# A change to a kernel

A Trainium2 kernel in raw Bass. Each change is traced through the code before it is run; then its result is given, and at the end why.

## The inputs

From the reference program:

~~~python
D_MODEL = 1024
BATCH = 1
SEQ = 512
DEPTH = 2
DEC_BATCH = 8
DEC_SEQ = 4
PAST_LEN = 256
PAGE_SIZE = 128
N_A = DEPTH // 2
N_B = DEPTH - N_A
RWKV_HEAD = 64
RWKV_H = D_MODEL // RWKV_HEAD
LORA_DECAY = 64
LORA_A = 64
LORA_V = 32
LORA_G = 160
GN_EPS = 64e-5
N_HEADS = 16
HEAD_DIM = 64
N_KV = 4
GROUP = N_HEADS // N_KV
CMP_STRIDE = 16
CMP_LEN = 2 * CMP_STRIDE
CMP_HID = 2 * HEAD_DIM
SEL_BLOCK = 64
N_SEL = 16
WINDOW = 512
Q_BLOCK = 64
QROW_BUDGET = 256
D_FF = 2816
RMS_EPS = 1e-6
NEG_INF = -1e30
FORCED_SCORE = 1e4
kernel_name = 'yoco_rwkv7_nsa_macaron_step'
RWKV_PARAMS = ('rw_mu', 'rw_w_rkv', 'rw_w0', 'rw_w1', 'rw_w2', 'rw_a0', 'rw_a1', 'rw_a2',
               'rw_g1', 'rw_g2', 'rw_k_k', 'rw_k_a', 'rw_r_k', 'rw_lnx_w', 'rw_lnx_b', 'rw_w_o')
~~~

The reference program's inputs, by name, type and shape:

~~~text
x_prompt: float32 [1, 512, 1024]
x_sample: float32 [8, 4, 1024]
cache_cs: float32 [20, 128, 4, 4, 64]
cache_win: float32 [8, 256, 2, 4, 64]
state_shift: float32 [1, 8, 1024]
state_wkv: float32 [1, 8, 16, 64, 64]
page_table: int32 [8, 2]
norm_g: float32 [2, 3, 1024]
ffn_w_in: float32 [2, 2, 1024, 5632]
ffn_w_out: float32 [2, 2, 2816, 1024]
rw_mu: float32 [1, 6, 1024]
rw_w_rkv: float32 [1, 3, 1024, 1024]
rw_w0: float32 [1, 1024]
rw_w1: float32 [1, 1024, 64]
rw_w2: float32 [1, 64, 1024]
rw_a0: float32 [1, 1024]
rw_a1: float32 [1, 1024, 64]
rw_a2: float32 [1, 64, 1024]
rw_g1: float32 [1, 1024, 160]
rw_g2: float32 [1, 160, 1024]
rw_k_k: float32 [1, 1024]
rw_k_a: float32 [1, 1024]
rw_r_k: float32 [1, 16, 64]
rw_lnx_w: float32 [1, 1024]
rw_lnx_b: float32 [1, 1024]
rw_w_o: float32 [1, 1024, 1024]
rw_v0: float32 [0, 1024]
rw_v1: float32 [0, 1024, 32]
rw_v2: float32 [0, 32, 1024]
kv_norm_g: float32 [1024]
kv_w: float32 [1024, 1536]
cmp_pos: float32 [2, 32, 64]
cmp_w1: float32 [2, 2048, 128]
cmp_w2: float32 [2, 128, 64]
b_w_in: float32 [1, 1024, 1072]
b_w_o: float32 [1, 1024, 1024]
final_g: float32 [1024]
~~~

## The kernel

This version passes the check below. Parts that the changes do not touch are left out, as marked.

~~~python
import math
from contextlib import ExitStack
import numpy as np
import concourse.bass as bass
from concourse import mybir
F32 = mybir.dt.float32
F32R = mybir.dt.float32r
I32 = mybir.dt.int32
ALU = mybir.AluOpType
ACT = mybir.ActivationFunctionType
AX = mybir.AxisListType.X
P = 128
D = 1024
DT = D // P
SEQ, DEC_B, DEC_T = 512, 8, 4
TOK = SEQ + DEC_B * DEC_T
HALF = TOK // 2
DFF = 2816
FT = DFF // P
FT_IN = (6, 6, 6, 4)
# ... lines 21 to 30 left out
SLOT = DT * TOK
RAW = 2 * D
EV = DT + 1
# ... lines 34 to 36 left out
WH = 6 * SLOT
WL = WH + 2 * RAW
FFN_END = WL + 2 * RAW
XR = 3 * SLOT
QTR = 4 * P
# ... lines 42 to 56 left out
ARENA = 10 * SLOT
# ... lines 58 to 73 left out
STAGES, IN_SLOTS, _k, _ks, _n = {}, {}, 0, 0, 0
def _stages(*stages):
    global _k, _ks, _n
    for name, pairs, split in stages:
        STAGES[name] = (_k, pairs, _ks if split else None)
        IN_SLOTS[name] = _n
# ... lines 80 to 93 left out
def end_of(name):
    return STAGES[name][0] + STAGES[name][1]
# ... lines 96 to 138 left out
    own = t // DEC_T == s // DEC_T
# ... lines 140 to 178 left out
        self.engine, self.sem, self.n = engine, sem, 0
    def do(self, instruction):
        instruction.then_inc(self.sem, 1)
        self.n += 1
        return self.n
    def wait(self, n=None):
        self.engine.wait_ge(self.sem, self.n if n is None else n)
def program(nc, I, O):
    with ExitStack() as ctx:
        def sb(name, shape, dt=F32):
            return ctx.enter_context(nc.sbuf_tensor(name, shape, dt))
        def sem(name):
            return ctx.enter_context(nc.semaphore(name))
        base = -(-nc.sbuf_base // 32) * 32
        arena = sb("arena", [P, ARENA])
        raw = sb("raw", [P, 2, RAW])
# ... lines 195 to 203 left out
        ring_h, ring_l = split_at("ring_h", WH, 7 * QTR), split_at("ring_l", WL, 7 * QTR)
        wh, wl = split_at("wh", WH, 2, RAW), split_at("wl", WL, 2, RAW)
        const = sb("const", [P, C_ALL])
        sg = sb("sg", [P, 2, TOK])
# ... lines 208 to 210 left out
        rr = sb("rr", [P, TOK])
# ... lines 212 to 216 left out
        pst = ctx.enter_context(nc.psum_tensor("banks", [P, 8, 512], F32))
        def ar(off, *shape, p0=0, p1=P):
# ... lines 219 to 226 left out
            elif len(shape) == 4:
                v = v.rearrange("p (a b c d) -> p a b c d", a=shape[0], b=shape[1], c=shape[2])
            return v
# ... lines 230 to 243 stand in the diff
            if f % 2:
                return 2 * j + part
            return [(x, p) for n in range(5) for x, p in ((n, 0), (n - 1, 1)) if 0 <= x < 4].index((j, part))
        def stage_waits(engine, f, j):
            if j >= len(XSTG[f]):
                engine.wait_ge(xop_split, 8 * f + order_of(f, j - len(XSTG[f]), 1) + 1)
# ... lines 250 to 256 left out
        def halves(ap):
            return ap.rearrange("p (h c) -> p h c", h=2)
# ... lines 259 to 311 left out
        landed = [sem("slot0_landed"), sem("slot1_landed")]
        multiplied = [sem("slot0_multiplied"), sem("slot1_multiplied")]
        taken = [sem("set0_taken"), sem("set1_taken")]
        w_hi = [sem("slot0_high"), sem("slot1_high")]
        w_split = [sem("slot0_split"), sem("slot1_split")]
        gate_done = [sem("gate0_done"), sem("gate1_done")]
# ... lines 318 to 324 stand in the diff
        acc_step, xh_done, xn_split, rr_ready = sem("acc_step"), sem("xh_done"), sem("xn_split"), sem("rr_ready")
        gate_scaled = [sem("gate0_scaled"), sem("gate1_scaled")]
# ... lines 327 to 371 left out
        def _(sp):
            def stream(name, src):
                k0, n, _ = STAGES[name]
                with sp.Fori(0, n) as i:
                    for s in range(2):
                        sp.wait_ge(multiplied[s], i + k0)
                        sp.dma_start(raw[:, s, :], src[bass.ds(2 * i + s, 1)].rearrange("o p c -> p (o c)"))\
                            .then_inc(landed[s], 16)
# ... lines 380 to 409 stand in the diff
                for c in "ABCD":
                    a = tiles_before(f"in{c}{f}")
                    stream_split(f"in{c}{f}", I["w_in"][f, a:a + FT_IN["ABCD".index(c)]],
                                 after=after if c == "A" else None)
                    stream_split(f"out{c}{f}", I["w_out"][f], a * P)
            for part in range(4):
                sp.dma_start(hT[:, 2 * part:2 * part + 2], I["x"][:, 2 * part:2 * part + 2])\
                    .then_inc(x_in[part], 16)
# ... lines 418 to 436 left out
        def _(pe):
# ... lines 438 to 441 left out
            def take_split(s, k, ks):
                pe.wait_ge(w_split[s], ks + 1)
                pe.wait_ge(taken[s], k)
            def norm(n, bank=0):
                if n == 0:
                    pe.wait_ge(const_in, 16)
                pe.wait_ge(acc_step, EV * (n + 1))
                for half in range(2):
                    last = mm(pst[:, bank + half, 0:HALF], ones, acc[:, half * HALF:(half + 1) * HALF],
                              start=True, stop=True)
                last.then_inc(sum_done, 1)
# ... lines 453 to 469 left out
            def split_stage(name, ah, al, ready=None, n=None):
                k0, pairs, ks = STAGES[name]
# ... lines 472 to 483 left out
            def eighth(bank, quarter, f, b, js, start, stop):
                for j in js:
                    w = slice((4 * quarter + j) * P, (4 * quarter + j + 1) * P)
                    xh_j, xl_j = xop_h[f][j][:, b, :], xop_l[f][j][:, b, :]
                    for wt, x, first, last in ((ring_h, xh_j, start and j == 0, False), (ring_h, xl_j, False, False),
# ... lines 489 to 534 stand in the diff
            def out_stage(name):
                k0, pairs, ks = STAGES[name]
                f, tiles, hidden = int(name[-1]), FT_IN["ABCD".index(name[3])], hidden_before(name)
                def tile(s, ft):
                    return times(4 * s, s, ft, hh[f][:, ft, :], hl[f][:, ft, :], ft == 0, ft == tiles - 1)
                for x in range(2):
                    pe.wait_ge(hid_done[x], hidden + tiles // 2 - 1)
# ... lines 542 to 1053 left out
        def _(act):
            def split(name, i, s):
                k0, _, ks = STAGES[name]
                cols = cols_of(name)
                act.wait_ge(landed[s], (i + k0) * 16 + 16)
                act.wait_ge(multiplied[s], i + k0)
                act.activation(wh[:, s, 0:cols], raw[:, s, 0:cols], ACT.Copy).then_inc(w_hi[s], 1)
            def pipeline(name, finish, following=None, after=None, begun=False, unroll=False):
                pairs = STAGES[name][1]
                def pair(i, begun=False):
                    if not begun:
                        split(name, i, 1)
                    finish(i, 0)
                    split(name, i + 1, 0)
                    finish(i, 1)
                if begun:
                    pair(0, True)
                if unroll:
                    for i in range(1 if begun else 0, pairs - 1):
                        pair(i)
                else:
                    with act.Fori(1 if begun else 0, pairs - 1) as i:
                        pair(i)
                split(name, pairs - 1, 1)
                finish(pairs - 1, 0)
                if following:
                    following()
# ... lines 1081 to 1102 stand in the diff
                act.activation(wh[:, s, 0:cols_of(name)], raw[:, s, 0:cols_of(name)], ACT.Copy).then_inc(w_hi[s], 1)
            def high(q, t, dst):
                act.activation(dst[:, t, :], hT[:, t, :], ACT.Copy, scale=par(q, t)).then_inc(xh_done, 1)
            def operands(f, q, j):
                stage_waits(act, f, j)
                x = staged(f, j)
                for t, out in ((2 * j, x[:, 0:8:7, :]), (2 * j + 1, x[:, 1:3, :])):
                    act.activation(out, halves(hT[:, t, :]), ACT.Copy, scale=par(q, t)).then_inc(xg_done, 1)
                act.wait_ge(xg_done, 8 * f + 2 * j + 2)
                act.activation(xop_h[f][j][:, 0:3, :], x[:, 0:3, :], ACT.Copy).then_inc(xop_hi, 1)
            def operand_sums(f, j):
                act.wait_ge(xt_done, 4 * f + j + 1)
                act.activation(xop_h[f][j][:, 3:7, :], staged(f, j)[:, 3:7, :], ACT.Copy).then_inc(xop_hi, 1)
# ... lines 1116 to 1127 left out
            def operands_of(name, n, f, q):
                k0 = STAGES[name][0]
                def finish(i, s):
                    j = 2 * i + s
                    act.wait_ge(taken[s], i + k0 + 1)
# ... lines 1133 to 1135 left out
                    operand_sums(f, j)
                return finish
            def norm(n, bank=0):
# ... lines 1139 to 1144 stand in the diff
                def tail(t):
                    s = t % 2
                    act.wait_ge(hid_ready[s], hidden + t // 2 + 1)
# ... lines 1148 to 1181 stand in the diff
                for x, c in enumerate("ABCD"):
                    out, k = f"out{c}{f}", end_of(f"out{c}{f}")
                    in_stage(f"in{c}{f}", out, before if c == "A" else None)
                    if c == "D":
# ... lines 1186 to 1194 stand in the diff
                act.wait_ge(filled[b], seen[b])
# ... lines 1196 to 1201 left out
            for j in range(4):
# ... lines 1203 to 1213 stand in the diff
            ffn(0, 1, before=0)
            norm(1)
            for n, (fn, out) in enumerate(((ACT.Tanh, sg[0:64, 0, :]), (ACT.Copy, sg[0:64, 1, :]),
# ... lines 1217 to 1221 left out
                act.activation(halves(out), pst[0:m, 2 * n:2 * n + 2, 0:HALF], fn).then_inc(lora_act, 1)
# ... lines 1223 to 1230 left out
            k0, pairs, _ = STAGES["v"]
# ... lines 1232 to 1308 left out
            act.activation(halves(gn_rows), empty(0)[32:48, :, 0:HALF], ACT.Sqrt, bias=eps[32:48, 1:2],
                           scale=1.0 / HD).then_inc(emptied[0], 1)
            act.wait_ge(wkv_out, 32)
# ... lines 1312 to 1320 stand in the diff
            for n in range(2 * pairs):
                s = n % 2
                act.wait_ge(multiplied[s], k0 + n // 2 + 1)
                for m in range(2):
                    ins = act.activation(halves(kvT[:, 2 * n + m, :]), bank2(4 * s + 2 * m), ACT.Copy)
                ins.then_inc(taken[s], 1)
# ... lines 1327 to 1355 left out
            for n in range(10):
# ... lines 1357 to 1361 left out
                    dst, m = v_new[:, n - 8, :], 32
# ... lines 1363 to 1375 stand in the diff
                if n == 1:
                    norm(4, 4)
# ... lines 1378 to 1435 left out
            split("bo", 0, 0)
            act.wait_ge(o_taken, DT + 4)
# ... lines 1438 to 1445 stand in the diff
        def _(dve):
            own = Steps(dve, dve_step)
            do = own.do
            def split(name, i, s):
                ks = STAGES[name][2]
                cols = cols_of(name)
                dve.wait_ge(w_hi[s], i + ks + 1)
                dve.tensor_tensor(wl[:, s, 0:cols], raw[:, s, 0:cols], wh[:, s, 0:cols].bitcast(F32), ALU.subtract)\
                   .then_inc(w_split[s], 1)
            def pipeline(name, finish, following=None, after=None, begun=False, unroll=False):
                pairs = STAGES[name][1]
                def pair(i, begun=False):
                    if not begun:
                        split(name, i, 1)
                    finish(i, 0)
                    split(name, i + 1, 0)
                    finish(i, 1)
                if begun:
                    pair(0, True)
                if unroll:
                    for i in range(1 if begun else 0, pairs - 1):
                        pair(i)
                else:
                    with dve.Fori(1 if begun else 0, pairs - 1) as i:
                        pair(i)
                split(name, pairs - 1, 1)
                finish(pairs - 1, 0)
                if following:
                    following()
# ... lines 1475 to 1492 stand in the diff
                dve.tensor_tensor(xop_l[f][j][:, c, :], staged(f, j)[:, c, :],
                                  xop_h[f][j][:, c, :].bitcast(F32), ALU.subtract).then_inc(xop_split, 1)
            def clear(n):
                if n:
                    dve.wait_ge(sum_done, n)
                dve.memset(acc[:], 0.0).then_inc(acc_step, 1)
# ... lines 1499 to 1511 left out
            def norm(n, q, last=False):
                inverse_root(n)
                for ft in range(DT):
                    ins = dve.scalar_tensor_tensor(out=xn[:, ft, :], in0=hT[:, ft, :], scalar=par(q, ft),
                                                   in1=rr[:], op0=ALU.mult, op1=ALU.mult)
                    if last:
                        ins.then_inc(y_done, 1)
                if not last:
                    ins.then_inc(xn_done, 1)
            def in_stage(name, out, before=None):
                f, slots = int(name[-1]), 2 * STAGES[name][1]
                k0, hidden = STAGES[name][0], hidden_before(name)
                def tail(t):
                    s = t % 2
                    dve.wait_ge(hid_hi[s], hidden + t // 2 + 1)
                    dve.tensor_tensor(hl[f][:, t, :], sg[:, s, :], hh[f][:, t, :].bitcast(F32), ALU.subtract)\
# ... lines 1528 to 1564 stand in the diff
                    out, rooted = f"out{c}{f}", 16 * f + 4 * x
                    in_stage(f"in{c}{f}", out, before if c == "A" else None)
                    if c == "D":
                        clear(n)
                        pipeline(out, add(out, 1, 0.5, n, scaled, rooted=rooted), following, begun=True,
# ... lines 1570 to 1577 stand in the diff
                    dve.wait_ge(multiplied[s], i + (k0 + 1))
# ... lines 1579 to 1616 left out
            do(dve.tensor_scalar(const[:, C_PAR + 21 * 8:C_PAR + 22 * 8],
                                 const[:, C_PAR + Q_KA * 8:C_PAR + Q_KA * 8 + 8], -1.0, 1.0, ALU.mult, ALU.add))
# ... lines 1619 to 1630 stand in the diff
            ffn(0, 1, before=lambda: inverse_root(0))
# ... lines 1632 to 1815 left out
            for ft in range(DT):
# ... lines 1817 to 1819 left out
                dve.tensor_tensor(halves(t_r[:, ft, :]), halves(t_r[:, ft, :]), buf, ALU.mult)\
                   .then_inc(emptied[b], 1)
            clear(2)
# ... lines 1823 to 1832 stand in the diff
            ffn(1, 3, before=second_root)
            norm(3, Q_KVN)
# ... lines 1835 to 1845 left out
            dve.wait_ge(vt_ev, 10)
# ... lines 1847 to 1860 stand in the diff
                s = n % 2
                if n + 1 < 2 * pairs:
# ... lines 1863 to 1866 left out
                dve.wait_ge(multiplied[s], k0 + n // 2 + 1)
# ... lines 1868 to 1987 left out
            for ft in range(DT):
                dve.wait_ge(oh_done, ft + 1)
# ... lines 1990 to 1997 stand in the diff
        def _(pool):
            own = Steps(pool, pool_step)
            def operand_sums(f, j):
                x = staged(f, j)
                b11, b21, b22, t1, t2, t3, t4, b12 = (x[:, n, :] for n in range(8))
                pool.wait_ge(xg_done, 8 * f + 2 * j + 1)
                pool.tensor_tensor(t1, b12, b11, ALU.subtract).then_inc(t_step, 1)
                pool.wait_ge(xg_done, 8 * f + 2 * j + 2)
                pool.wait_ge(t_step, 8 * f + 2 * j + 1)
                pool.tensor_tensor(t2, b22, t1, ALU.subtract).then_inc(t_step, 1)
                pool.tensor_tensor(t3, b22, b12, ALU.subtract)
                pool.wait_ge(t_step, 8 * f + 2 * j + 2)
                pool.tensor_tensor(t4, b21, t2, ALU.subtract).then_inc(xt_done, 1)
            def weight_sums(name):
# ... lines 2012 to 2031 stand in the diff
                operand_sums(0, j)
            weight_sums("inA0")
# ... lines 2034 to 2039 left out
                .then_inc(win_out, 16)
# ... lines 2041 to 2047 stand in the diff
            pool.wait_ge(shifts_done, 1)
# ... lines 2049 to 2067 left out
            for ft in range(DT):
# ... lines 2069 to 2073 left out
                                             UU[0:32, o:o + 64].unsqueeze(1).to_broadcast([32, DEC_B, HD]), seq,
                                             ALU.mult)
                ins.then_inc(um_u_ready, 1)
            pool.wait_ge(wkv_ready, DT)
            pool.dma_start(O["s_wkv"], s0T).then_inc(wkv_out, 16)
            for j in range(4):
# ... lines 2080 to 2086 stand in the diff
            pool.wait_ge(multiplied[0], k)
            pool.wait_ge(multiplied[1], k)
# ... lines 2089 to 2112 left out
            pool.wait_ge(taken[1], k)
# ... lines 2114 to 2119 left out
            pool.wait_ge(vt_ev, 10)
            for b in range(DEC_B):
                pool.dma_start(O["s_winv"][b, PAST - DEC_T:PAST, :], v_new[DEC_T * b:DEC_T * b + DEC_T, 1, :])\
                    .then_inc(win_out, 16)
            for j in range(4):
# ... lines 2125 to 2131 stand in the diff
            pool.wait_ge(multiplied[1], k)
            pool.dma_start(wgt, I["w_gate"]).then_inc(gate_w_in, 16)
            pool.wait_ge(rr_ready, 5)
            pool.memset(sg[:].rearrange("p a b -> p (a b)")[:, 0:1024], 0.0).then_inc(qbd_zero, 1)
# ... lines 2136 to 2146 left out
            for S in range(PAIRS):
# ... lines 2148 to 2162 left out
                        .then_inc(caches_in, 16)
                if S == DEC_B * NPG:
                    sample_gates()
            pool.dma_start(vwin_c, I["win_v"].rearrange("b (g p) c -> p (b g) c", g=NPG)).then_inc(vwin_in, 16)
            for j in range(4):
                operand_sums(3, j)
            for c in "ABCD":
                weight_sums(f"in{c}3")
def tiles_of(w, group):
    k, n = w.shape[-2:]
    lead = w.shape[:-2]
# ... lines 2174 to 2232 left out
    for name, shape in _OUTS.items():
# ... lines 2234 to 2249 left out
~~~

## The check

Each version is built for the chip and then run in the instruction-level simulator with its race detector on. The run must end, and the outputs must be finite and agree with the reference within bounds. A version can fail by a data race, a semaphore race, a deadlock, NaN or inf, wrong values, a read of memory that it has not written, or a refusal by the build. The simulator fills memory that was never written with NaN and refuses most reads of bytes that still belong to an earlier tile.

## Change 1, to the kernel above

~~~diff
--- before.py
+++ after.py
@@ -230,14 +230,17 @@
         hT, xn = ar(H0, DT, TOK), ar(XN, DT, TOK)
         sums_w = ar(SUMS, 4 * QTR)
         up = [ar(WH + 7 * QTR, HALF), ar(WL + 7 * QTR, HALF)]
+        up_both = arena[:, WH + 7 * QTR:WH + 7 * QTR + 4 * RAW].rearrange("p (h c) -> p h c", h=2)[:, :, 0:HALF]
         def raw_part(s, g, half):
             return raw[:, s, :].rearrange("p (g j h c) -> p g h j c", g=2, h=2, c=P)[:, g, half]
         def quarters(ap):
-            n = ap.shape[1] // QTR
-            return ap.rearrange("p (j c) -> p j c", c=P) if n == 1 else ap.rearrange("p (h j c) -> p h j c", h=n, c=P)
-        RAW_PARTS = ((slice(0, 2 * QTR),
-                      lambda s: raw[:, s, 0:D].rearrange("p (j h c) -> p h j c", h=2, c=P)),
-                     (slice(2 * QTR, 3 * QTR), lambda s: raw_part(s, 1, 1)))
+            return ap.rearrange("p (j c) -> p j c", c=P)
+        def weight_part(s, e):
+            return {0: lambda: raw_part(s, 0, 0), 3: lambda: raw_part(s, 0, 1), 5: lambda: raw_part(s, 1, 1)}.get(
+                e, lambda: quarters(sums_w[:, QTR * SUM_AT[e]:QTR * (SUM_AT[e] + 1)]))()
+        SUM_AT = {1: 0, 2: 1, 4: 2, 6: 3}
+        def ring_part(ring, e):
+            return quarters(ring[:, QTR * e:QTR * (e + 1)])
         def staged(f, j):
             return ar(XSTG[f][j % len(XSTG[f])], 8, HALF)
         def order_of(f, j, part):
@@ -318,7 +321,8 @@
         hid_hi = [sem("hidden0_high"), sem("hidden1_high")]
         hid_done = [sem("hidden0_done"), sem("hidden1_done")]
         eighth_done, snap, up_done = sem("eighth_done"), sem("snap"), sem("up_done")
-        sums, sums_hi, sums_split = sem("sums"), sem("sums_high"), sem("sums_split")
+        pool_sums, dve_sums, part_hi, part_split = (
+            sem("pool_sums"), sem("dve_sums"), sem("part_high"), sem("part_split"))
         hid_ready = [sem("hidden0_ready"), sem("hidden1_ready")]
         xg_done, xt_done, xop_hi, xop_split = sem("xg_done"), sem("xt_done"), sem("xop_high"), sem("xop_split")
         t_step = sem("t_step")
@@ -380,30 +384,19 @@
             def stream_split(name, src, c0=0, after=None, free=None):
                 k0, n, ks = STAGES[name]
                 cols = cols_of(name)
-                slots, is_in = IN_SLOTS[name], name.startswith("in")
-                alone = after or free or is_in
                 def one(i, s):
                     sp.wait_ge(w_split[s], i + ks)
-                    if is_in and slots + 2 * i:
-                        sp.wait_ge(sums, 4 * i + 2 * (slots + s) - 2)
-                    elif not is_in:
-                        sp.wait_ge(sums, 2 * (slots + s) - 2)
                     sp.dma_start(raw[:, s, 0:cols],
                                  src[bass.ds(2 * i + s, 1)].rearrange("o p c -> p (o c)")[:, c0:c0 + cols])\
                         .then_inc(landed[s], 16)
-                if alone:
+                if after or free:
                     for s in range(2):
                         if after:
                             sp.wait_ge(multiplied[s], end_of(after))
-                        elif free and s == 1:
+                        elif s == 1:
                             free()
                         one(0, s)
-                if is_in:
-                    for i in range(1, n):
-                        for s in range(2):
-                            one(i, s)
-                    return
-                with sp.Fori(1 if alone else 0, n) as i:
+                with sp.Fori(1 if after or free else 0, n) as i:
                     for s in range(2):
                         one(i, s)
             def stream_ffn(f, after=None):
@@ -489,46 +482,68 @@
                                                (ring_l, xh_j, False, stop and j == 3)):
                         ins = mm(pst[:, bank, 0:HALF], wt[:, w], x, start=first, stop=last, skip_group_check=True)
                 return ins
-            def in_slot(name, i, s, fresh=False, n=None):
+            def in_slot(name, i, s, fresh=False, n=None, opens=False):
                 f = int(name[-1])
                 k0, _, ks = STAGES[name]
                 slot = IN_SLOTS[name] + s
-                x_bank, y_bank, w_bank, z_bank = range(4 * s, 4 * s + 4)
-                take_split(s, i + k0, i + ks)
+                x_bank, w_bank, y_bank, z_bank = range(4 * s, 4 * s + 4)
+                def part(e):
+                    pe.wait_ge(part_split, i * 12 + (6 * slot + min(e, 5) + 1))
+                def snapped(x):
+                    pe.wait_ge(snap, i * 8 + (4 * slot + x))
+                pe.wait_ge(taken[s], i + k0)
                 if s == 1 and n is not None:
                     pe.wait_ge(root_done, n + 1)
+                part(0)
+                if opens:
+                    pe.wait_ge(xop_split, 8 * f + 1)
+                    for bank in (y_bank, z_bank):
+                        eighth(bank, 0, f, 0, [0], True, True)
                 if fresh:
                     for j in range(3):
                         pe.wait_ge(xop_split, 8 * f + order_of(f, j, 0) + 1)
-                        eighth(y_bank, 1, f, 1, [j], True, True)
                         eighth(x_bank, 0, f, 0, [j], True, True)
+                    part(1)
+                    for j in range(3):
                         pe.wait_ge(xop_split, 8 * f + order_of(f, j, 1) + 1)
-                        eighth(w_bank, 2, f, 6, [j], True, True)
+                        eighth(w_bank, 1, f, 5, [j], True, True)
                     pe.wait_ge(xop_split, 8 * f + order_of(f, 3, 0) + 1)
-                    eighth(y_bank, 1, f, 1, [3], True, True)
                     eighth(x_bank, 0, f, 0, [3], True, True).then_inc(eighth_done, 1)
-                    pe.wait_ge(xop_split, 8 * f + 8)
-                    eighth(w_bank, 2, f, 6, [3], True, True).then_inc(eighth_done, 1)
+                    part(3)
+                    snapped(1)
+                    eighth(y_bank, 3, f, 1, range(4), False, True)
+                    pe.wait_ge(xop_split, 8 * f + order_of(f, 3, 1) + 1)
+                    eighth(w_bank, 1, f, 5, [3], True, True).then_inc(eighth_done, 1)
+                    part(2)
+                    eighth(x_bank, 2, f, 4, range(4), False, True).then_inc(eighth_done, 1)
+                    if n is not None:
+                        norm(n, 4)
+                    snapped(3)
+                    part(4)
+                    eighth(x_bank, 4, f, 3, [0], False, True).then_inc(eighth_done, 1)
+                    eighth(x_bank, 4, f, 3, [1, 2, 3], False, True).then_inc(eighth_done, 1)
                 else:
-                    eighth(y_bank, 1, f, 1, range(4), True, True)
                     eighth(x_bank, 0, f, 0, range(4), True, True).then_inc(eighth_done, 1)
-                    eighth(w_bank, 2, f, 6, range(4), True, True).then_inc(eighth_done, 1)
-                pe.wait_ge(sums_split, i * 4 + (2 * slot + 1))
-                pe.wait_ge(snap, i * 8 + (4 * slot + 1))
-                eighth(x_bank, 3, f, 4, range(4), False, True).then_inc(eighth_done, 1)
-                if s == 0 and n is not None:
-                    norm(n, 4)
-                eighth(z_bank, 4, f, 3, range(4), True, True).then_inc(eighth_done, 1)
-                pe.wait_ge(snap, i * 8 + (4 * slot + 2))
-                eighth(x_bank, 5, f, 5, range(4), False, True).then_inc(eighth_done, 1)
-                pe.wait_ge(sums_split, i * 4 + (2 * slot + 2))
-                pe.wait_ge(snap, i * 8 + (4 * slot + 3))
+                    part(1)
+                    eighth(w_bank, 1, f, 5, range(4), True, True).then_inc(eighth_done, 1)
+                    part(2)
+                    snapped(1)
+                    eighth(x_bank, 2, f, 4, range(4), False, True).then_inc(eighth_done, 1)
+                    part(3)
+                    eighth(y_bank, 3, f, 1, range(4), False, True).then_inc(eighth_done, 1)
+                    part(4)
+                    snapped(3)
+                    eighth(x_bank, 4, f, 3, range(4), False, True).then_inc(eighth_done, 1)
+                pe.wait_ge(w_split[s], i + (ks + 1))
+                eighth(w_bank, 5, f, 6, range(4), False, True).then_inc(eighth_done, 1)
+                part(6)
+                snapped(4)
                 eighth(z_bank, 6, f, 2, range(4), False, True).then_inc(multiplied[s], 1)
             def in_stage(name, fresh=False, n=None):
                 pairs = STAGES[name][1]
                 if fresh:
                     for s in range(2):
-                        in_slot(name, 0, s, s == 0, n)
+                        in_slot(name, 0, s, s == 0, n, True)
                 with pe.Fori(1 if fresh else 0, pairs) as i:
                     for s in range(2):
                         in_slot(name, i, s)
@@ -1081,22 +1096,18 @@
                 finish(pairs - 1, 1)
                 if after:
                     after()
-            def weights_a(name, t, used=None):
-                k0, s = STAGES[name][0], t % 2
-                act.wait_ge(landed[s], (k0 + t // 2) * 16 + 16)
+            def weights(name, t, e, used=None):
+                k0, n, s = STAGES[name][0], IN_SLOTS[name] + t, t % 2
+                if e in (0, 3, 5):
+                    act.wait_ge(landed[s], (k0 + t // 2) * 16 + 16)
+                elif e in (1, 4):
+                    act.wait_ge(pool_sums, 2 * n + (1 if e == 1 else 2))
+                else:
+                    act.wait_ge(dve_sums, 2 * n + (1 if e == 2 else 2))
                 if used:
                     used()
-                for c, part in RAW_PARTS:
-                    ins = act.activation(quarters(ring_h[:, c]), part(s), ACT.Copy)
-                ins.then_inc(w_hi[s], 1)
-            def weights_s(name, t, used=lambda g: None):
-                n = IN_SLOTS[name] + t
-                act.wait_ge(sums, 2 * n + 1)
-                used(1)
-                act.activation(ring_h[:, 3 * QTR:6 * QTR], sums_w[:, 0:3 * QTR], ACT.Copy).then_inc(sums_hi, 1)
-                act.wait_ge(sums, 2 * n + 2)
-                used(2)
-                act.activation(ring_h[:, 6 * QTR:7 * QTR], sums_w[:, 3 * QTR:4 * QTR], ACT.Copy).then_inc(sums_hi, 1)
+                act.activation(ring_part(ring_h, e), weight_part(s, e), ACT.Copy)\
+                   .then_inc(w_hi[s] if e == 5 else part_hi, 1)
             def out_weights(name, s):
                 k0 = STAGES[name][0]
                 act.wait_ge(landed[s], k0 * 16 + 16)
@@ -1139,6 +1150,13 @@
                 act.wait_ge(sum_done, n + 1)
                 act.activation(halves(rr[:]), bank2(bank), ACT.Sqrt, bias=eps[:, 0:1], scale=1.0 / D)\
                    .then_inc(root_done, 1)
+            def first_weights(name, k=None):
+                def some(es, s):
+                    def go():
+                        for e in es:
+                            weights(name, 0, e, (lambda: act.wait_ge(multiplied[s], k)) if k is not None else None)
+                    return go
+                return some(range(4), 0), some(range(4, 7), 1)
             def in_stage(name, out, n=None):
                 f, slots = int(name[-1]), 2 * STAGES[name][1]
                 k0, hidden = STAGES[name][0], hidden_before(name)
@@ -1148,34 +1166,42 @@
                     act.activation(hh[f][:, t, :], sg[:, s, :], ACT.Copy).then_inc(hid_hi[s], 1)
                 for t in range(slots):
                     s, k = t % 2, IN_SLOTS[name] + t
-                    x, z = pst[:, 4 * s, 0:HALF], pst[:, 4 * s + 3, 0:HALF]
+                    x, w, y, z = (pst[:, 4 * s + n, 0:HALF] for n in range(4))
+                    def following(e):
+                        if t + 1 < slots:
+                            weights(name, t + 1, e)
+                        elif e == 1:
+                            out_weights(out, 0)
+                        elif e == 5:
+                            out_weights(out, 1)
+                    act.wait_ge(eighth_done, 6 * k + 1)
+                    act.activation(y, x, ACT.Copy).then_inc(snap, 1)
+                    following(0)
+                    if t == 0 and n is not None:
+                        act.wait_ge(acc_step, EV * (n + 1))
                     if hidden + t // 2:
                         act.wait_ge(hid_done[s], hidden + t // 2)
+                    act.wait_ge(eighth_done, 6 * k + 2)
+                    act.activation(sg[:, s, 0:HALF], w, ACT.Copy).then_inc(snap, 1)
+                    following(1)
+                    act.wait_ge(eighth_done, 6 * k + 3)
+                    act.wait_ge(snap, 4 * k + 2)
+                    act.activation(w, x, ACT.Copy).then_inc(snap, 1)
                     if t == 0 and n is not None:
-                        act.wait_ge(acc_step, EV * (n + 1))
-                    act.wait_ge(eighth_done, 5 * k + 1)
-                    act.activation(sg[:, s, 0:HALF], x, ACT.Copy).then_inc(snap, 1)
+                        norm(n, 4)
                     if t:
                         tail(t - 1)
-                    act.wait_ge(eighth_done, 5 * k + 2)
-                    if t + 1 < slots:
-                        weights_a(name, t + 1)
-                    else:
-                        out_weights(out, 0)
-                    act.wait_ge(eighth_done, 5 * k + 3)
-                    act.activation(sg[:, s, HALF:TOK], x, ACT.Copy).then_inc(snap, 1)
-                    if t == 0 and n is not None:
-                        norm(n, 4)
-                    act.wait_ge(eighth_done, 5 * k + 4)
-                    act.activation(up[1], z, ACT.Copy).then_inc(snap, 1)
-                    act.wait_ge(eighth_done, 5 * k + 5)
-                    act.activation(up[0], x, ACT.Copy).then_inc(snap, 1)
-                    if t + 1 < slots:
-                        weights_s(name, t + 1, lambda g, k=k, s=s, m=k0 + t // 2 + 1:
-                                  act.wait_ge(eighth_done, 5 * k + 5) if g == 1 else act.wait_ge(multiplied[s], m))
-                    else:
-                        out_weights(out, 1)
-                    act.wait_ge(gate_scaled[s], hidden + t // 2 + 1)
+                    following(2)
+                    act.wait_ge(eighth_done, 6 * k + 4)
+                    following(3)
+                    act.wait_ge(eighth_done, 6 * k + 5)
+                    act.activation(z, x, ACT.Copy).then_inc(snap, 1)
+                    following(4)
+                    act.wait_ge(eighth_done, 6 * k + 6)
+                    following(5)
+                    act.wait_ge(multiplied[s], k0 + t // 2 + 1)
+                    following(6)
+                    act.wait_ge(taken[s], k0 + t // 2 + 1)
                     act.activation(sg[:, s, :], sg[:, s, :], ACT.Silu).then_inc(gate_done[s], 1)
                 tail(slots - 1)
             def ffn(f, n, following=None, before=None, scaled=None):
@@ -1186,9 +1212,7 @@
                         pipeline(out, squares(out, n, scaled), following, begun=True, unroll=scaled is not None)
                     else:
                         nxt = f"in{'ABCD'[x + 1]}{f}"
-                        pipeline(out, lambda i, s: None,
-                                 lambda: weights_a(nxt, 0, lambda: act.wait_ge(multiplied[0], k)),
-                                 lambda: weights_s(nxt, 0, lambda g: act.wait_ge(multiplied[1], k)), begun=True)
+                        pipeline(out, lambda i, s: None, *first_weights(nxt, k), begun=True)
             seen = [0, 0, 0, 0]
             def empty(b):
                 seen[b] += 1
@@ -1203,11 +1227,12 @@
                 act.wait_ge(x_in[j], 16)
                 operands(0, Q_G00, j)
                 if j == 1:
-                    weights_a("inA0", 0)
+                    weights("inA0", 0, 0)
                 if j:
                     operand_sums(0, j - 1)
             operand_sums(0, 3)
-            weights_s("inA0", 0)
+            for e in range(1, 7):
+                weights("inA0", 0, e)
             for ft in range(DT):
                 square(0, ft, ft % 2)
             act.wait_ge(const_in, 16)
@@ -1312,9 +1337,9 @@
             finish = operands_of("wo", 2, 1, Q_G02)
             for n in range(4):
                 if n == 3:
-                    weights_a("inA1", 0)
+                    first_weights("inA1")[0]()
                 finish(n // 2, n % 2)
-            weights_s("inA1", 0)
+            first_weights("inA1")[1]()
             ffn(1, 3, before=2)
             norm(3)
             k0, pairs, _ = STAGES["kv"]
@@ -1363,13 +1388,14 @@
                 act.activation(dst, pst[0:m, b, 0:256], ACT.Copy).then_inc(vt_ev, 1)
             act.wait_ge(kv_out, 16)
             act.wait_ge(keys_kept, 1)
-            weights_a("inA2", 0)
             for j in range(4):
                 operands(2, Q_G10, j)
+                weights("inA2", 0, j)
                 if j:
                     operand_sums(2, j - 1)
-            weights_s("inA2", 0)
             operand_sums(2, 3)
+            for e in range(4, 7):
+                weights("inA2", 0, e)
             ffn(2, 4, lambda: split("q", 0, 0), scaled=(Q_G11, xh))
             for n in range(1, 2 * STAGES["q"][1]):
                 split("q", n // 2, n % 2)
@@ -1438,8 +1464,7 @@
             for ft in range(DT):
                 act.activation(xh[:, ft, :], oT[:, ft, :], ACT.Copy).then_inc(oh_done, 1)
             pipeline("bo", operands_of("bo", 5, 3, Q_G12),
-                     lambda: weights_a("inA3", 0, lambda: act.wait_ge(multiplied[0], end_of("bo"))),
-                     lambda: weights_s("inA3", 0, lambda g: act.wait_ge(multiplied[1], end_of("bo"))), unroll=True)
+                     *first_weights("inA3", end_of("bo")), unroll=True)
             ffn(3, 6, before=5)
             norm(6)
         @block.vector
@@ -1475,18 +1500,34 @@
                 finish(pairs - 1, 1)
                 if after:
                     after()
-            def weights_a(name, t):
-                ks, s = STAGES[name][2], t % 2
-                dve.wait_ge(w_hi[s], ks + t // 2 + 1)
-                for c, part in RAW_PARTS:
-                    ins = dve.tensor_tensor(quarters(ring_l[:, c]), part(s), quarters(ring_h[:, c].bitcast(F32)),
-                                            ALU.subtract)
-                ins.then_inc(w_split[s], 1)
-            def weights_s(name, t, part):
-                n, c = IN_SLOTS[name] + t, (slice(3 * QTR, 6 * QTR), slice(6 * QTR, 7 * QTR))[part]
-                dve.wait_ge(sums_hi, 2 * n + part + 1)
-                dve.tensor_tensor(ring_l[:, c], sums_w[:, c.start - 3 * QTR:c.stop - 3 * QTR],
-                                  ring_h[:, c].bitcast(F32), ALU.subtract).then_inc(sums_split, 1)
+            def weights(name, t, e):
+                k0, ks, n, s = STAGES[name][0], STAGES[name][2], IN_SLOTS[name] + t, t % 2
+                s3, s2, s1, s4 = (quarters(sums_w[:, QTR * x:QTR * (x + 1)]) for x in range(4))
+                if e == 1:
+                    dve.wait_ge(landed[s], (k0 + t // 2) * 16 + 16)
+                    dve.wait_ge(pool_sums, 2 * n + 1)
+                    if n:
+                        dve.wait_ge(part_split, 6 * n - 3)
+                    dve.tensor_tensor(s2, raw_part(s, 1, 1), s3, ALU.subtract).then_inc(dve_sums, 1)
+                if e == 3:
+                    dve.wait_ge(dve_sums, 2 * n + 1)
+                    if n:
+                        dve.wait_ge(part_split, 6 * n)
+                    dve.tensor_tensor(s4, raw_part(s, 0, 1), s2, ALU.subtract).then_inc(dve_sums, 1)
+                if e == 5:
+                    dve.wait_ge(w_hi[s], ks + t // 2 + 1)
+                else:
+                    dve.wait_ge(part_hi, 6 * n + min(e, 5) + 1)
+                ins = dve.tensor_tensor(ring_part(ring_l, e), weight_part(s, e), ring_part(ring_h, e).bitcast(F32),
+                                        ALU.subtract)
+                ins.then_inc(w_split[s] if e == 5 else part_split, 1)
+            def first_weights(name):
+                def some(es):
+                    def go():
+                        for e in es:
+                            weights(name, 0, e)
+                    return go
+                return some(range(4)), some(range(4, 7))
             def low_operands(f, j, part):
                 c = (slice(0, 3), slice(3, 7))[part]
                 dve.wait_ge(xop_hi, 8 * f + order_of(f, j, part) + 1)
@@ -1528,37 +1569,34 @@
                        .then_inc(hid_done[s], 1)
                 for t in range(slots):
                     s, k, h = t % 2, IN_SLOTS[name] + t, hidden + t // 2 + 1
-                    x, y, w, z = (pst[:, 4 * s + n, 0:HALF] for n in range(4))
-                    g0, g1 = sg[:, s, 0:HALF], sg[:, s, HALF:TOK]
-                    dve.wait_ge(snap, 4 * k + 1)
-                    do(dve.tensor_tensor(g0, y, g0, ALU.add))
+                    x, w = (pst[:, 4 * s + n, 0:HALF] for n in range(2))
+                    def following(e):
+                        if t + 1 < slots:
+                            weights(name, t + 1, e)
+                        elif e == 1:
+                            split(out, 0, 0)
+                        elif e == 5:
+                            split(out, 0, 1)
+                    following(0)
+                    following(1)
                     if t:
                         tail(t - 1)
-                    if t + 1 < slots:
-                        weights_a(name, t + 1)
-                    else:
-                        split(out, 0, 0)
                     if t == 0 and before:
                         before()
+                    following(2)
+                    following(3)
                     dve.wait_ge(snap, 4 * k + 4)
-                    dve.tensor_tensor(up[1], x, up[1], ALU.add).then_inc(up_done, 1)
-                    dve.tensor_tensor(up[0], w, up[0], ALU.add).then_inc(up_done, 1)
+                    dve.tensor_tensor(up[1], x, sg[:, s, 0:HALF], ALU.add).then_inc(up_done, 1)
+                    following(4)
+                    dve.wait_ge(eighth_done, 6 * k + 6)
+                    dve.tensor_tensor(up[0], w, sg[:, s, 0:HALF], ALU.add).then_inc(up_done, 1)
+                    following(5)
                     dve.wait_ge(multiplied[s], k0 + t // 2 + 1)
-                    dve.tensor_tensor(g1, z, g1, ALU.add).then_inc(taken[s], 1)
-                    own.wait()
-                    dve.wait_ge(taken[s], k0 + t // 2 + 1)
-                    dve.tensor_tensor(sg[:, s, :], sg[:, s, :], rr[:], ALU.mult).then_inc(gate_scaled[s], 1)
-                    if t + 1 < slots:
-                        weights_s(name, t + 1, 0)
-                    else:
-                        split(out, 0, 1)
+                    dve.wait_ge(up_done, 2 * k + 2)
+                    dve.tensor_tensor(halves(sg[:, s, :]), pst[:, 4 * s + 2:4 * s + 4, 0:HALF], halves(rr[:]), ALU.mult)                       .then_inc(taken[s], 1)
+                    following(6)
                     dve.wait_ge(gate_done[s], h)
-                    dve.wait_ge(up_done, 2 * k + 2)
-                    dve.tensor_tensor(sg[:, s, 0:HALF], sg[:, s, 0:HALF], up[0], ALU.mult)
-                    dve.tensor_tensor(sg[:, s, HALF:TOK], sg[:, s, HALF:TOK], up[1], ALU.mult)\
-                       .then_inc(hid_ready[s], 1)
-                    if t + 1 < slots:
-                        weights_s(name, t + 1, 1)
+                    dve.tensor_tensor(halves(sg[:, s, :]), halves(sg[:, s, :]), up_both, ALU.mult)                       .then_inc(hid_ready[s], 1)
                 tail(slots - 1)
             def ffn(f, n, following=None, before=None, scaled=None):
                 for x, c in enumerate("ABCD"):
@@ -1570,8 +1608,7 @@
                                  unroll=scaled is not None)
                     else:
                         nxt = f"in{'ABCD'[x + 1]}{f}"
-                        pipeline(out, add(out, 1, 0.5, rooted=rooted), lambda: weights_a(nxt, 0),
-                                 lambda: [weights_s(nxt, 0, p) for p in range(2)], begun=True)
+                        pipeline(out, add(out, 1, 0.5, rooted=rooted), *first_weights(nxt), begun=True)
             def add(name, tiles, factor, n=None, scaled=None, rooted=None, operands=None):
                 k0 = STAGES[name][0]
                 def finish(i, s):
@@ -1619,12 +1656,12 @@
             for j in range(4):
                 low_operands(0, j, 0)
                 if j == 1:
-                    weights_a("inA0", 0)
+                    weights("inA0", 0, 0)
                 if j:
                     low_operands(0, j - 1, 1)
             low_operands(0, 3, 1)
-            for part in range(2):
-                weights_s("inA0", 0, part)
+            for e in range(1, 7):
+                weights("inA0", 0, e)
             for ft in range(DT):
                 sum_square(0, ft, ft % 2)
             dve.wait_ge(const_in, 16)
@@ -1823,10 +1860,9 @@
             finish = add("wo", 2, 1.0, 2, operands=1)
             for n in range(4):
                 if n == 3:
-                    weights_a("inA1", 0)
+                    first_weights("inA1")[0]()
                 finish(n // 2, n % 2)
-            for part in range(2):
-                weights_s("inA1", 0, part)
+            first_weights("inA1")[1]()
             def second_root():
                 inverse_root(2)
                 dve.wait_ge(wkv_out, 32)
@@ -1847,14 +1883,14 @@
             dve.wait_ge(kv_out, 16)
             dve.tensor_copy(ar(KEYS, 4, TOK), kvT[:, 0:4, :]).then_inc(keys_kept, 1)
             dve.wait_ge(keys_kept, 1)
-            weights_a("inA2", 0)
             for j in range(4):
                 low_operands(2, j, 0)
+                weights("inA2", 0, j)
                 if j:
                     low_operands(2, j - 1, 1)
-            for part in range(2):
-                weights_s("inA2", 0, part)
             low_operands(2, 3, 1)
+            for e in range(4, 7):
+                weights("inA2", 0, e)
             ffn(2, 4, lambda: split("q", 0, 0), scaled=(0, Q_G11, xh, xl))
             k0, pairs, _ = STAGES["q"]
             for n in range(2 * pairs):
@@ -1990,8 +2026,7 @@
                 dve.tensor_tensor(xl[:, ft, :], oT[:, ft, :], xh[:, ft, :].bitcast(F32), ALU.subtract)\
                    .then_inc(o_split, 1)
             clear(5)
-            pipeline("bo", add("bo", 2, 1.0, 5, operands=3), lambda: weights_a("inA3", 0),
-                     lambda: [weights_s("inA3", 0, p) for p in range(2)], unroll=True)
+            pipeline("bo", add("bo", 2, 1.0, 5, operands=3), *first_weights("inA3"), unroll=True)
             ffn(3, 6, before=lambda: inverse_root(5))
             norm(6, Q_FIN, last=True)
         @block.gpsimd
@@ -2012,20 +2047,14 @@
                 k0, pairs, _ = STAGES[name]
                 for t in range(2 * pairs):
                     n, s = IN_SLOTS[name] + t, t % 2
-                    a11, a12, a21, a22 = (raw_part(s, g, half) for g in range(2) for half in range(2))
-                    s2, s1, s3, s4 = (quarters(sums_w[:, QTR * x:QTR * (x + 1)]) for x in range(4))
+                    s3, s1 = (quarters(sums_w[:, QTR * x:QTR * (x + 1)]) for x in (0, 2))
                     pool.wait_ge(landed[s], 16 * (k0 + t // 2 + 1))
                     if n:
-                        pool.wait_ge(sums_split, 2 * n - 1)
-                    do(pool.tensor_tensor(s1, a21, a22, ALU.add))
-                    pool.tensor_tensor(s3, a11, a21, ALU.subtract)
-                    own.wait()
-                    pool.tensor_tensor(s2, s1, a11, ALU.subtract).then_inc(sums, 1)
+                        pool.wait_ge(part_split, 6 * n - 4)
+                    pool.tensor_tensor(s3, raw_part(s, 0, 0), raw_part(s, 1, 0), ALU.subtract).then_inc(pool_sums, 1)
                     if n:
-                        pool.wait_ge(sums_split, 2 * n)
-                    pool.wait_ge(sums, 2 * n + 1)
-                    pool.tensor_tensor(s4, a12, s2, ALU.subtract).then_inc(sums, 1)
-            do = own.do
+                        pool.wait_ge(part_split, 6 * n - 1)
+                    pool.tensor_tensor(s1, raw_part(s, 1, 0), raw_part(s, 1, 1), ALU.add).then_inc(pool_sums, 1)
             pool.dma_start(const[:, C_PAR:C_PAR + 21 * 8], I["params"]).then_inc(params_in, 16)
             pool.dma_start(const[:, 0:C_PAR], I["const"]).then_inc(const_in, 16)
             for j in range(4):
@@ -2041,7 +2070,7 @@
             pool.dma_start(O["s_winv"][:, 0:PAST - DEC_T, :], I["win_v"][:, DEC_T:PAST, :]).then_inc(win_out, 16)
             for c in "BCD":
                 weight_sums(f"in{c}0")
-            pool.wait_ge(sums_split, 2 * FT)
+            pool.wait_ge(part_split, 6 * FT)
             pool.dma_start(w_g2a, I["g2"][0:P]).then_inc(lora_in, 16)
             pool.dma_start(w_g2b, I["g2"][P:160]).then_inc(lora_in, 16)
             pool.dma_start(expand, I["expand"]).then_inc(expand_in, 16)
@@ -2080,7 +2109,7 @@
                 operand_sums(1, j)
             for c in "ABCD":
                 weight_sums(f"in{c}1")
-            pool.wait_ge(sums_split, 4 * FT)
+            pool.wait_ge(part_split, 12 * FT)
             pool.wait_ge(shift_out, 16)
             pool.dma_start(cw1, I["cw1"]).then_inc(cw_in, 16)
             k = end_of("outD1")
@@ -2125,7 +2154,7 @@
                 operand_sums(2, j)
             for c in "ABCD":
                 weight_sums(f"in{c}2")
-            pool.wait_ge(sums_split, 6 * FT)
+            pool.wait_ge(part_split, 18 * FT)
             pool.dma_start(att, I["att"]).then_inc(att_in, 16)
             k = end_of("outD2")
             pool.wait_ge(multiplied[0], k)
~~~

### Trace

1. Hunks in order.
 - Views: `up_both`, `weight_part`, `ring_part`, `SUM_AT`. The ring order becomes a11, s3, s2, a12, s1, a22, s4.
 - Semaphores: `sums`, `sums_hi`, `sums_split` become `pool_sums`, `dve_sums`, `part_hi`, `part_split`.
 - SP: the waits on `sums` go, leaving `w_split` and `multiplied`.
 - PE `in_slot`: banks become x, w, y, z = 4s..4s+3. There are six `eighth_done` per slot, and `opens` touches y and z.
 - ACT: `weights(name, t, e)` and `first_weights`. Snaps now write PSUM (y, w, z) and `sg`.
 - ACT order: calls move at f = 0, 1, 2, 3.
 - DVE: it computes s2 and s4 itself. `gate_scaled` and the `own` step in the gate go, and gate and up are merged over halves.
 - Pool: only s3 and s1 remain. `do = own.do` goes, and the final waits become multiples of `6 * FT`.

2. Algebra. Let P1 = a11·b11, P2 = a12·b21, P3 = s4·b22, P4 = a22·t4, P5 = s1·t1, P6 = s2·t2, P7 = s3·t3.
 - x goes P1, P1+P6, P1+P6+P5. y is P1 (snap 1) plus P2.
 - `sg` holds P7. w becomes P1+P6 (snap 3) plus P4. z becomes P1+P6+P5 (snap 4) plus P3.
 - up[1] = x + P7 and up[0] = w + P7.
 - The old code gave the same four sums. s2 = a22 − s3 = a21 + a22 − a11, as before. Values agree.

3. Does a matmul with start False add onto what ACT wrote in y and z? The Trainium skill's PSUM page says ScalarE writes leave the written bits alone, and the add happens where the bit is set.
 - `opens` runs `eighth(bank, 0, f, 0, [0], True, True)` on y and z for both slots, setting columns 0..271.
 - `norm(n, 4)` starts only banks 4 and 5, which are x and w of set 1. `out_stage` passes base bank `4 * s`; the body of `times` is left out, but a start there on the same columns would also leave the bits set.
 - w's bits come from P7's start. The seeds are kept.

4. Counts. For slot n, `part_hi` and `part_split` rise by 6, and e = 6 maps through `min(e, 5)+1` to 6. PE waits `i*12 + 6*slot + ...`, and n = slot + 2i, so they match.
 - Fresh `eighth_done`: x0 (1), w1 (2), x2 (3), two pieces of x4 (4, 5), w5 (6). y3 precedes number 4. Nonfresh also gives six.
 - Snaps: four per slot. Consistent.

5. PSUM order inside a slot. x2 waits snap 1, x4 waits snap 3, z6 waits snap 4, and w5 comes after snap 3, which itself waited `snap, 4 * k + 2`. While ACT handles x and w, PE is on y or has been held. DVE reads w after `eighth_done, 6 * k + 6`, while PE is on z. Gate reads y and z after `multiplied`. No shared bank is left unordered.

6. Was the removed `sums` wait protecting raw? Pool's last raw read is s1 (`pool_sums` 2n+2). ACT e = 4 waits for that, DVE e = 4 waits `part_hi` 6n+5, and DVE e = 5 then increments `w_split`. The DMA wait on `w_split` therefore covers Pool through that chain.

7. `sums_w` reuse: s3 waits 6n−4 (e = 1 of n−1), s1 waits 6n−1 (e = 4), s2 waits 6n−3, s4 waits 6n. DVE's s4 read of s2 is followed by e = 6, whose `part_hi` depends on `dve_sums`, before the next s2. Covered.

8. `up_both`: WH = 26112, so the slice spans 29696..37888, inside 43520. The halves are 4096 apart = WL − WH, matching `up`. The gate takes one PSUM input and `rr`, which is legal. `sg` is rewritten after `up_done, 2 * k + 2`, and that wait also follows the `rr` writes.

9. Removing Pool's `do`: whether a left-out Pool line still uses it is not visible, so nothing is rested on it.

10. First weights at f = 0. ACT does `weights("inA0", 0, 0)` at j == 1, which needs only `landed`. All four `operands` and the operand sums are issued before `for e in range(1, 7)`. Pool runs four `operand_sums(0, j)` then `weight_sums("inA0")`. Pool's waits need only ACT's operands, so e = 1 is served. f = 0 proceeds.

11. First weights at f = 1. ACT:
 `if n == 3: first_weights("inA1")[0]()` then `finish(n // 2, n % 2)`.
 The first closure runs e = 0, 1, 2, 3. The old call here was `weights_a`, which waited only for `landed`. Now e = 1 runs `act.wait_ge(pool_sums, 2 * n + 1)`. f = 0 has FT = 22 slots, so n = 22 and the wait is for 45. After f = 0, `pool_sums` stands at 44.
 Who makes 45? Pool's `weight_sums("inA1")`. On Pool it comes after `for j in range(4)` with `operand_sums(1, j)`. At j = 3 that call waits `xg_done` for 8 + 6 + 1 = 15.
 Who makes 15? ACT's `operands` with f = 1, j = 3. f = 0 left 8, and j = 0, 1, 2 give 14. In `operands_of`, `j = 2 * i + s`, so j = 3 belongs to `finish(1, 1)`, the call after the closure.

12. Could the lines left out of `finish` (1133 to 1135) issue j = 3 early? `operands` for j = 3 reads `hT` tiles 6 and 7, which the fourth wo slot updates. ACT's finish waits `taken[s], i + k0 + 1` for that slot, and only printed j reaches it. An earlier issue would use stale `hT`. Does DVE free the ring? Its own `first_weights("inA1")[0]()` also precedes finish(3), and its e = 1 waits `pool_sums` too.
 The cycle: ACT waits Pool's 45th sum, Pool waits ACT's 15th `xg_done`. Both waits sit in program order ahead of the instruction that would satisfy the other.

13. Remaining places. f = 2: ACT does `operands(2, Q_G10, j)` then `weights("inA2", 0, j)`. At j = 1 it waits for `pool_sums` 89, while Pool still needs `operands` j = 2 and 3 before `weight_sums("inA2")`. f = 3: `following()` runs e = 0..3 before `finish(pairs - 1, 1)`, and Pool again has four `operand_sums(3, j)` first. Both repeat the shape but are not reached.

14. Weighing. The f = 0 data path, banks and raw reuse trace clean on the printed lines. The cycle at the start of f = 1 does not depend on timing: no schedule supplies `pool_sums` 45 or `xg_done` 15. The forecast is that the run stops there, with ACT, DVE and Pool waiting on one another.

Verdict before the run: it deadlocks (chance of passing: 4 in 100).

### Result

The version deadlocked.

~~~text
DeadlockException: Deadlock detected!
simulate(): machine quiescent with 9 timeline(s) still parked — deadlock:
  Core 0: ACT waits for PL, PL waits for ACT.
  The program has branches, so an instruction said to be still to come may never run.
  Core 0: ACT is stuck at I-17355 (Activation, kernel.py:1109): pool_sums (Sem119) is 44 and must be >= 45. PL I-26770 (TensorTensor, kernel.py:2054) would add 1, but comes 6 instructions after I-26761, where PL is stuck; 131 more instructions would add to it.
  Core 0: PL is stuck at I-26761 (TensorTensor, kernel.py:2039): xg_done (Sem125) is 14 and must be >= 15. ACT I-17362 (Activation, kernel.py:1121) would add 1, but comes 4 instructions after I-17355, where ACT is stuck; 17 more instructions would add to it.
  Core 0: SP is stuck at I-27771 (FusedRegOps, just before kernel.py:389): slot0_split (Sem108) is 27 and must be >= 28. DVE I-22603 (TensorTensor, kernel.py:1521) would add 1, but comes 16 instructions after I-22576, where DVE is stuck; 73 more instructions would add to it.
  Core 0: DVE is stuck at I-22576 (EventSemaphore, just before kernel.py:1511): pool_sums (Sem119) is 44 and must be >= 45. PL I-26770 (TensorTensor, kernel.py:2054) would add 1, but comes 6 instructions after I-26761, where PL is stuck; 131 more instructions would add to it.
~~~

## Trying a fix

Steps 11 and 12 found it: ACT and DVE hold at `pool_sums` 44 of 45, and Pool holds at `xg_done` 14 of 15. Step 13's twins before `inA2` and `inA3` need the same cure: only e = 0 may precede the last operands; SP merely follows DVE.

~~~diff
--- before.py
+++ after.py
@@ -1157,5 +1157,6 @@
                             weights(name, 0, e, (lambda: act.wait_ge(multiplied[s], k)) if k is not None else None)
                     return go
-                return some(range(4), 0), some(range(4, 7), 1)
+                cut = 1 if name[2] == "A" else 4
+                return some(range(cut), 0), some(range(cut, 7), 1)
             def in_stage(name, out, n=None):
                 f, slots = int(name[-1]), 2 * STAGES[name][1]
@@ -1391,9 +1392,10 @@
             for j in range(4):
                 operands(2, Q_G10, j)
-                weights("inA2", 0, j)
+                if j == 0:
+                    weights("inA2", 0, 0)
                 if j:
                     operand_sums(2, j - 1)
             operand_sums(2, 3)
-            for e in range(4, 7):
+            for e in range(1, 7):
                 weights("inA2", 0, e)
             ffn(2, 4, lambda: split("q", 0, 0), scaled=(Q_G11, xh))
@@ -1528,5 +1530,6 @@
                             weights(name, 0, e)
                     return go
-                return some(range(4)), some(range(4, 7))
+                cut = 1 if name[2] == "A" else 4
+                return some(range(cut)), some(range(cut, 7))
             def low_operands(f, j, part):
                 c = (slice(0, 3), slice(3, 7))[part]
@@ -1886,9 +1889,10 @@
             for j in range(4):
                 low_operands(2, j, 0)
-                weights("inA2", 0, j)
+                if j == 0:
+                    weights("inA2", 0, 0)
                 if j:
                     low_operands(2, j - 1, 1)
             low_operands(2, 3, 1)
-            for e in range(4, 7):
+            for e in range(1, 7):
                 weights("inA2", 0, e)
             ffn(2, 4, lambda: split("q", 0, 0), scaled=(0, Q_G11, xh, xl))
~~~

Part 0 needs only landed data, so the last operands now precede every wait on Pool's sums in all three places. Each part is still issued once in order, so counts hold. At `inA3` parts 1 to 3 wait on `multiplied[1]`, while part 0 has already waited on `multiplied[0]`, so slot 0 stays guarded. The other stage boundaries keep four early parts. The main risk is a race or wrong value in f = 1 to 3, unrun so far. Chance of passing: 77 in 100.

The patched version passed the check.

The pass confirms that the cycle is gone and that `inA2` and `inA3` run through; their hunks were not tested alone. This is in the simulator, not on a chip. The patch cures the fault. It gives up the early start of parts 1 to 3 at three places; at `inA1` and `inA3`, splitting Pool's `weight_sums` ahead of its last `operand_sums` is another place for the cure.

## Why change 1 failed

A wait may stand ahead of older work in an engine's program only if what satisfies it does not need that work. The waits in the printed code give this rule. Before the change, `weights_a` waited only on `landed` at this place, and the sum-dependent `weights_s` followed the fourth finish.

A chip would hang too: the code's waits form the cycle, and the Trainium skill's PSUM page gives ScalarE and GpSimdE strict FIFO queues.

The trace in hindsight. The verdict was right, and step 11 decided it. One detail is false, in step 14: "ACT, DVE and Pool waiting on one another". The cycle the message names is ACT and Pool; DVE waits on Pool's sums, and neither of the two stuck waits is on a semaphore that DVE raises. Step 5's "PE is on y or has been held" is too narrow: in a slot that is not fresh, PE may be on w during snap 1, and in any slot it may be on x during snap 2 and on w during snap 4. In each case that is a bank ACT is not using, so the step's conclusion stands.

Step 12 rested partly on the left-out lines of `finish`; the message settles that the 15th increment comes after ACT's stuck instruction. Step 13's further cycles were not reached in the failing version. The patched version reorders ACT and DVE at both places, so it has neither. Its pass also answers step 9's doubt about the removed `do` and supports the seeded accumulation of step 3, in the simulator only.

To carry over. When a split of one operation into smaller pieces moves some that wait on another engine ahead of older work, check that the other engine's producer does not sit, in its own program order, behind a wait for that older work. Check every place where the order changes, here inA1, inA2 and inA3 among them.
